# A change to a kernel

A Trainium2 kernel in raw Bass. Each change is traced through the code before it is run; then its result is given, and at the end why.

## The inputs

From the reference program:

~~~python
D_MODEL = 1024
BATCH = 1
SEQ = 512
DEPTH = 2
N_MIXERS = 2
N_SGU_LAYERS = (DEPTH + 1) // 2
N_SWA_LAYERS = DEPTH // 2
CHUNK = 128
SGU_WIDTH = 2 * D_MODEL
SGU_GROUPS = 16
SGU_GROUP_DIM = SGU_WIDTH // SGU_GROUPS
HEAD_DIM = 64
N_HEADS = D_MODEL // HEAD_DIM
N_KV_HEADS = 4
KV_GROUP = N_HEADS // N_KV_HEADS
WINDOW = 128
BLOCK = WINDOW
REL_BUCKETS = 32
REL_MAX_DIST = 128
D_FF = 2816
CONV_WIDTH = 3
EPS = 1e-6
kernel_name = "hybrid_sgu_swa_convffn"
_drawn_inputs = setup_inputs
def setup_inputs(seed: int = 0) -> dict:
    key = jax.random.key(seed)
    ks = jax.random.split(key, 20)
    f32 = jnp.float32
    nrm = lambda k, shape, scale: jax.random.normal(k, shape, f32) * scale
    return {
        "x": nrm(ks[0], (BATCH, SEQ, D_MODEL), 1.0),
        "mix_norm": 1.0 + nrm(ks[1], (DEPTH, D_MODEL), 0.05),
        "ffn_norm": 1.0 + nrm(ks[2], (DEPTH, D_MODEL), 0.05),
        "sgu_w_in": nrm(ks[3], (N_SGU_LAYERS, D_MODEL, 2 * SGU_WIDTH), D_MODEL ** -0.5),
        "sgu_v_gain": 1.0 + nrm(ks[4], (N_SGU_LAYERS, SGU_WIDTH), 0.05),
        "sgu_w_s": nrm(ks[5], (N_SGU_LAYERS, SGU_GROUPS, CHUNK, CHUNK), CHUNK ** -0.5),
        "sgu_b_s": 1.0 + nrm(ks[6], (N_SGU_LAYERS, SGU_GROUPS, CHUNK), 0.05),
        "sgu_w_out": nrm(ks[7], (N_SGU_LAYERS, SGU_WIDTH, D_MODEL), SGU_WIDTH ** -0.5),
        "attn_w_qkv": nrm(ks[8], (N_SWA_LAYERS, D_MODEL, (N_HEADS + 2 * N_KV_HEADS) * HEAD_DIM), D_MODEL ** -0.5),
        "attn_q_gain": 1.0 + nrm(ks[9], (N_SWA_LAYERS, HEAD_DIM), 0.05),
        "attn_k_gain": 1.0 + nrm(ks[10], (N_SWA_LAYERS, HEAD_DIM), 0.05),
        "attn_sinks": nrm(ks[11], (N_SWA_LAYERS, N_HEADS), 0.5),
        "attn_w_o": nrm(ks[12], (N_SWA_LAYERS, N_HEADS * HEAD_DIM, D_MODEL), (N_HEADS * HEAD_DIM) ** -0.5),
        "rel_bias": nrm(ks[13], (REL_BUCKETS, N_HEADS), 0.5),
        "ffn_w_up": nrm(ks[14], (DEPTH, D_MODEL, 2 * D_FF), D_MODEL ** -0.5),
        "ffn_conv_w": nrm(ks[15], (DEPTH, CONV_WIDTH, 2 * D_FF), CONV_WIDTH ** -0.5),
        "ffn_conv_b": nrm(ks[16], (DEPTH, 2 * D_FF), 0.02),
        "ffn_w_down": nrm(ks[17], (DEPTH, D_FF, D_MODEL), D_FF ** -0.5),
    }
def setup_inputs(seed=0):
    import zlib
    import numpy as np
    out = dict(_drawn_inputs(seed))
    spreads = {}
    factors = {'sgu_v_gain': 2.731,
     'attn_q_gain': 8.0,
     'attn_k_gain': 8.0,
     'attn_sinks': 64.0,
     'ffn_conv_b': 3.251}
    for name, (base, spread) in spreads.items():
        noise = np.random.default_rng([zlib.crc32(name.encode()), seed]).standard_normal(out[name].shape)
        drawn = base * np.exp(spread * noise) if base else spread * noise
        out[name] = __import__('jax').numpy.asarray(drawn.astype(out[name].dtype))
    for name, factor in factors.items():
        out[name] = (out[name] * factor).astype(out[name].dtype)
    return out
~~~

## The kernel

This version passes the check below. Parts that the changes do not touch are left out, as marked.

~~~python
import math
from contextlib import ExitStack
import numpy as np
import concourse.bass as bass
from concourse import mybir
F32 = mybir.dt.float32
F32R = mybir.dt.float32r
ALU = mybir.AluOpType
ACT = mybir.ActivationFunctionType
AX_X = mybir.AxisListType.X
P = 128
D_MODEL = 1024
SEQ = 512
KT = D_MODEL // P
TT = SEQ // P
GROUPS = 16
HEADS = 16
KV_HEADS = 4
HD = 64
D_FF = 2816
PAIRS = D_FF // P
BUCKETS = 32
MAX_DIST = 128
EPS = 1e-6
MASKED = -1e30
CHUNK = 1024
C_V = 0
C_U = C_V + 16
C_OUT = C_U + 16
C_UP0 = C_OUT + 2 * KT
C_DN0 = C_UP0 + 2 * PAIRS
C_KV = C_DN0 + 3 * KT
C_Q = C_KV + 4
C_WO = C_Q + KT
C_UP1 = C_WO + KT
C_DN1 = C_UP1 + 2 * PAIRS
CHUNKS = C_DN1 + 3 * KT
RING = 4
RAW = 2
AHEAD = 3
G_V, G_U, G_UP0, G_KV, G_UP1 = 0, 16, 32, 76, 80
A_S, A_OUT, A_DN0, A_WO, A_DN1 = 0, 16, 24, 32, 40
MISC = 7
B_S, B_T, B_O, B_Q = 0, 2, 4, 6
PC_MIX, PC_FFN, PC_VG, PC_CONV = 0, 2 * KT, 4 * KT, 4 * KT + GROUPS
PC_ALL = PC_CONV + 2 * 2 * PAIRS * 4
PR_QG, PR_KG, PR_SINK, PR_ALL = 0, HD, 2 * HD, 2 * HD + HEADS
SLOT_Q, SLOT_K, SLOT_V, SLOT_P = 0, 8, 12, 15
P_RING = 4
S_RING = 3
UNITS = KT * TT
Q_EARLY = 3
WO_STEP = 24
STEPS = WO_STEP + 16
WARM_UP = 24
LAG_T, LAG_PV, LAG_O = 3, 5, 6
def rolled(eng, n, body):
    body(0, True, n == 1)
    if n > 3:
        with eng.Fori(1, n - 1) as i:
            body(i, False, False)
    else:
        for i in range(1, n - 1):
            body(i, False, False)
    if n > 1:
        body(n - 1, False, True)
def build(nc, x_t, stream, cols, rows, ws_t, b_s, rel, onehot, masked, out_t):
    ctx = ExitStack()
    with ctx:
        def sb(name, shape, dt=F32):
            return ctx.enter_context(nc.sbuf_tensor(name, shape, dt))
        def sem(name):
            return ctx.enter_context(nc.semaphore(name))
        ps = ctx.enter_context(nc.psum_tensor("ps", [P, 8, 512], F32))
        h = sb("h", [P, KT, SEQ])
        hn_h = sb("hn_h", [P, KT, SEQ], F32R)
        hn_l = sb("hn_l", [P, KT, SEQ], F32R)
        act_h = sb("act_h", [P, PAIRS, SEQ], F32R)
        act_l = sb("act_l", [P, PAIRS, SEQ], F32R)
        raw = sb("raw", [P, RAW, CHUNK])
        w_h = sb("w_h", [P, RING, CHUNK], F32R)
        w_l = sb("w_l", [P, RING, CHUNK], F32R)
        work = sb("work", [P, 5632])
        r_row = sb("r_row", [P, SEQ])
# ... lines 85 to 118 left out
        kv = work[:, 0:2048].rearrange("p (t n) -> p t n", t=TT)
        kv_sq = work[:, 2048:2560].rearrange("p (r n) -> p r n", r=2)
        q_sq = r_row
        line_sb = soft[0:HEADS, :, :].rearrange("p a b -> p (a b)")
        k_n = work[:, 3584:4608].rearrange("p (t n) -> p t n", t=TT)
        rel_sb = work[0:BUCKETS, 0:HEADS]
        onehot_sb = work[0:BUCKETS, 512:896]
        masked_sb = work[0:HEADS, 1024:1408]
        v_h = act_h[:, SLOT_V:SLOT_V + 3, :].rearrange("p s n -> p (s n)")
        v_l = act_l[:, SLOT_V:SLOT_V + 3, :].rearrange("p s n -> p (s n)")
        def v_parts(v, t):
            return v[:, t * 384:(t + 1) * 384].rearrange("p (c z d) -> p c z d", c=2, z=3)[:, :, 0:3:2, :]
        def v_zeros(v):
            return v.rearrange("p (m z d) -> p m z d", m=2 * TT, z=3)[:, :, 1, :]
        lines = nc.dram_tensor("rel_lines", (HEADS, P, 384), F32, kind="Internal").ap()
        params_landed = sem("params_landed")
        rows_landed = sem("rows_landed")
        rel_landed = sem("rel_landed")
        x_landed = [sem(f"x_landed{d}") for d in range(KT)]
        raw_landed = [sem(f"raw_landed{s}") for s in range(RAW)]
        ws_landed = [sem(f"ws_landed{s}") for s in range(4)]
        b_landed = [sem(f"b_landed{s}") for s in range(4)]
        lines_stored = sem("lines_stored")
        bias_landed = [sem(f"bias_landed{c}") for c in range(2)]
        out_stored = sem("out_stored")
        hi_split = sem("hi_split")
        lo_split = sem("lo_split")
        chunk_used = sem("chunk_used")
        main_free = sem("main_free")
        out_free = sem("out_free")
        consts_zeroed = sem("consts_zeroed")
        consts_ready = sem("consts_ready")
        halves_ready = sem("halves_ready")
        table_loaded = sem("table_loaded")
        warmed = sem("warmed")
        gains_ready = sem("gains_ready")
        lines_summed = sem("lines_summed")
        lines_ready = sem("lines_ready")
        pads_zeroed = sem("pads_zeroed")
        hn_hi = sem("hn_hi")
        hn_lo = sem("hn_lo")
        squared = sem("squared")
        sq_added = sem("sq_added")
        col_summed = sem("col_summed")
        mean_ready = sem("mean_ready")
        r_ready = sem("r_ready")
        diag_ready = sem("diag_ready")
        row_spread = sem("row_spread")
        row_ready = sem("row_ready")
        v_full = sem("v_full")
        v_gelu = sem("v_gelu")
        v_squared = sem("v_squared")
        v_hi = sem("v_hi")
        v_lo = sem("v_lo")
        v_sum = sem("v_sum")
# ... lines 174 to 210 left out
        wo_first = sem("wo_first")
        q_summed = sem("q_summed")
        rx_ready = sem("rx_ready")
        q_scaled = sem("q_scaled")
        q_mean = sem("q_mean")
        q_pow = sem("q_pow")
        rq_ready = sem("rq_ready")
        s_full = sem("s_full")
        s_biased = sem("s_biased")
        s_max = sem("s_max")
        m_ready = sem("m_ready")
        sink_off = sem("sink_off")
        p_exp = sem("p_exp")
        sink_exp = sem("sink_exp")
        den = sem("den")
        rden = sem("rden")
        p_scaled = sem("p_scaled")
        p_turned = sem("p_turned")
        p_hi = sem("p_hi")
        p_lo = sem("p_lo")
        o_full = sem("o_full")
        o_hi = sem("o_hi")
        o_lo = sem("o_lo")
        block = ctx.enter_context(nc.Block())
        def operand_blocks(kb):
            return slice(kb * P, (kb + 1) * P)
        def filler_chunk(u):
            if u < 0 or u % 4 or u >= STEPS or 4 * (KT - Q_EARLY) <= u < WO_STEP:
                return None
            return C_Q + Q_EARLY + u // 4 if u < WO_STEP else C_WO + (u - WO_STEP) // 4
        def unit(u):
            return 2 * (u // 8) + u % 2, 2 * (u // 4 % 2) + u % 4 // 2
        def quad(x, q):
            n = q % 2 * 2 * P
            return x[:, 2 * (q // 2):2 * (q // 2) + 2, n:n + 2 * P].rearrange("p i (n q) -> p i n q", n=2)
        def quad_bank(q):
            return ps[:, B_O + q % 2, :].rearrange("p (n i q) -> p i n q", n=2, i=2)
        def settle(eng):
            eng.wait_ge(params_landed, 16)
        @block.sync
        def _(sp):
            def load(c, slot, again):
                if again:
                    sp.wait_ge(lo_split, c - RAW + 1)
                sp.dma_start(raw[:, slot, :], stream[c]).then_inc(raw_landed[slot], 16)
            sp.dma_start(colp[:], cols).then_inc(params_landed, 16)
            for d in range(KT):
                if d % 3 == 0 and d // 3 < RAW:
                    load(d // 3, d // 3, False)
                sp.dma_start(h[:, d, :], x_t[d]).then_inc(x_landed[d], 16)
            sp.dma_start(rowp[:], rows.partition_broadcast(P)).then_inc(rows_landed, 16)
            with sp.Fori(1, CHUNKS // RAW) as i:
                for k in range(RAW):
                    load(RAW * i + k, k, True)
            for d in range(KT):
                sp.wait_ge(out_free, A_DN1 + d + 1)
                sp.dma_start(out_t[d], h[:, d, :]).then_inc(out_stored, 16)
            sp.wait_ge(out_stored, 16 * KT)
        @block.gpsimd
        def _(pool):
# ... lines 271 to 280 left out
            def root(n_sem, n, dst, width, done):
                pool.wait_ge(n_sem, n)
                pool.tensor_tensor(dst, mean[:, 0:width], half_neg[:, 0:width], ALU.pow)\
                    .then_inc(done, 1)
            root(mean_ready, 1, r_col[:], TT, r_ready)
            def fetch(g, s, again):
                if again:
                    pool.wait_ge(wr_scaled, g - 3)
                    pool.wait_ge(out_free, A_S + g - 3)
                pool.dma_start(ring_w[:, s, :], ws_t[g]).then_inc(ws_landed[s], 16)
                pool.dma_start(ring_b[:, s, :], b_s[g].partition_broadcast(P)).then_inc(b_landed[s], 16)
            def mask(g, s, turn):
                pool.wait_ge(ws_landed[s], 16 * (turn + 1))
                settle(pool)
                pool.affine_select(out=ring_w[:, s, :], in_=ring_w[:, s, :], compare_op=ALU.is_ge, fill=0.0,
                                   base=0, pattern=[[1, P]], channel_multiplier=-1).then_inc(ws_masked, 1)
# ... lines 297 to 304 left out
            for i in range(1, GROUPS // 4):
                for s in range(4):
                    fetch(4 * i + s, s, True)
                    mask(4 * i + s, s, i)
            root(mean_ready, 2, r_col[:], TT, r_ready)
            root(mean_ready, 3, r_col[:], TT, r_ready)
            pool.wait_ge(chunk_used, C_KV)
            pool.wait_ge(r_ready, 3)
            pads = [act[rows_, SLOT_K + x:SLOT_K + 4:2, :] for act in (act_h, act_l)
                    for x, rows_ in ((0, slice(HD, P)), (1, slice(0, HD)))]
            for i, part in enumerate([*pads, v_zeros(v_h), v_zeros(v_l)]):
                pool.memset(part.bitcast(F32), 0.0).then_inc(padded, 1)
                pool.wait_ge(padded, i + 1)
            root(k_mean, 1, r_k[:], TT * KV_HEADS, rk_ready)
            def q_root(j):
                part = slice(8 * j, 8 * j + 8)
                pool.wait_ge(q_mean, j + 1)
                pool.tensor_tensor(r_q[:, part], mean[:, part], half_neg[:, 0:8], ALU.pow).then_inc(q_pow, 1)
            q_root(0)
            q_root(1)
            pool.wait_ge(lo_split, C_Q + Q_EARLY + AHEAD)
            for u in range(STEPS + 1):
                if u % 4 == 1 and u // 4 + 2 < KT:
                    jq = u // 4 + 2
                    pool.wait_ge(q_hi, jq + 1)
                    pool.wait_ge(q_copied, jq - 1)
                    pool.tensor_tensor(act_l[:, SLOT_Q + jq, :], q_plain[:],
                                       act_h[:, SLOT_Q + jq, :].bitcast(F32), ALU.subtract).then_inc(q_split, 1)
                if 1 <= u < UNITS + 1:
                    w = u - 1
                    first_key = P if unit(w)[1] == 0 else 0
                    pool.wait_ge(rden, w + 1)
                    for x in range(2):
                        part = at_s[:, w % S_RING, x, first_key:]
                        pool.tensor_scalar(part, part, soft[:, 5, 2 * w + x:2 * w + x + 1], 1.0, ALU.mult,
                                           ALU.mult).then_inc(p_scaled, 1)
                if u % 4 == 3 and u // 4 + 2 < KT:
                    q_root(u // 4 + 2)
                back = 2 if u < WO_STEP else 1
                if filler_chunk(u - back) is not None:
                    c = filler_chunk(u - back) + AHEAD
                    pool.wait_ge(hi_split, c + 1)
                    pool.tensor_tensor(w_l[:, c % RING, :], raw[:, c % RAW, :], w_h[:, c % RING, :].bitcast(F32),
                                       ALU.subtract).then_inc(lo_split, 1)
            for d in range(KT):
                pool.wait_ge(squared, KT * 3 + d + 1)
                if d == 0:
                    pool.tensor_copy(sq_sum, sq).then_inc(sq_added, 1)
                else:
                    pool.wait_ge(sq_added, KT * 3 + d)
                    pool.tensor_tensor(sq_sum, sq_sum, sq, ALU.add).then_inc(sq_added, 1)
            root(mean_ready, 4, r_col[:], TT, r_ready)
        @block.scalar
        def _(act):
            def tick(c, slot):
                if isinstance(c, int) and c + AHEAD >= CHUNKS:
                    return
                split(c + AHEAD, (slot + AHEAD) % RING, True)
            def split(c, slot, again):
                act.wait_ge(raw_landed[slot % RAW], 16 * (c // RAW + 1) if isinstance(c, int)
                            else (c - slot % RAW) * (16 // RAW) + 16)
                if again and not (isinstance(c, int) and c < RING):
                    act.wait_ge(chunk_used, c - RING + 1)
                act.activation(w_h[:, slot, :], raw[:, slot % RAW, :], ACT.Copy).then_inc(hi_split, 1)
            def spread_hi(n, d, gain, ready, count, first):
                if not first:
                    act.wait_ge(sq_added, KT * n + d)
                act.wait_ge(ready, count)
                settle(act)
                act.activation(hn_h[:, d, :], h[:, d, :], ACT.Copy, scale=gain).then_inc(hn_hi, 1)
                act.activation(sq, h[:, d, :], ACT.Square).then_inc(squared, 1)
            def project(n, base, a_base, chunks, gain_col):
                per = {3: 4, 2: 2, 1: 4}[chunks]
                def body(i, first, last):
                    for dd in range(per):
                        d = i * per + dd
                        for k in range(chunks):
                            tick(base + (i * per + dd) * chunks + k, (dd * chunks + k) % RING)
                        if n < 4:
                            spread_hi(n, d, colp[:, gain_col + d:gain_col + d + 1] if isinstance(d, int)
                                      else colp[:, bass.ds(gain_col + d, 1)], out_free, a_base + d + 1,
                                      first and dd == 0)
                rolled(act, KT // per, body)
            def ffn(layer, base, g_base):
                def body(i, first, last):
                    for k in range(4):
# ... lines 391 to 393 left out
                        pair = PAIRS * layer + 2 * i + k // 2
                        if k % 2 == 0 and not (first and k == 0):
                            pp = 2 * i + k // 2 - 1
                            act.wait_ge(prod, pair)
                            settle(act)
                            act.activation(act_h[:, pp, :], ff_p[:, (k // 2 + 1) % 2, :], ACT.Copy)\
                                .then_inc(prod_hi, 1)
                        if not (first and k < 2):
                            tick(base + tile, k)
                        if k % 2 == 1:
                            act.wait_ge(conv_2, n)
                            act.activation(ff_c[:, k - 1, :], ff_c[:, k - 1, :], ACT.Silu)\
                                .then_inc(silu_done, 1)
                        act.wait_ge(main_free, g + 1)
                        if not (first and layer == 0):
                            act.wait_ge(prod, pair - 1)
                        settle(act)
                        pc = PC_CONV + 4 * (44 * layer + tile)
                        act.activation(ff_c[:, k, :], ff_a[:, k % 2, 2:514], ACT.Identity,
                                       bias=colp[:, bass.ds(pc + 3, 1)], scale=colp[:, bass.ds(pc + 2, 1)])\
                            .then_inc(conv_0, 1)
                tick(base, 0)
                tick(base + 1, 1)
                rolled(act, PAIRS // 2, body)
                act.wait_ge(prod, PAIRS * (layer + 1))
                act.activation(act_h[:, PAIRS - 1, :], ff_p[:, 1, :], ACT.Copy).then_inc(prod_hi, 1)
            act.wait_ge(consts_ready, 1)
            act.activation(ones_r[:], ones[:, 0:1], ACT.Copy).then_inc(table_loaded, 1)
            act.wait_ge(params_landed, 16)
            for d in range(KT):
                if d % 3 == 0 and d // 3 < RAW:
                    split(d // 3, d // 3, False)
                act.wait_ge(x_landed[d], 16)
                act.activation(hn_h[:, d, :], h[:, d, :], ACT.Copy, scale=colp[:, PC_MIX + d:PC_MIX + d + 1])\
                    .then_inc(hn_hi, 1)
            for d in range(KT):
                if d == 2:
                    split(2, 2, False)
                if d >= 2:
                    act.wait_ge(sq_added, d - 1)
                act.activation(sq_start[d % 2], h[:, d, :], ACT.Square).then_inc(squared, 1)
            def v_block(j, first, last):
                for q in range(4):
                    tick(C_V + 4 * j + q, q)
                for t in range(TT):
                    u = 4 * j + t
                    act.wait_ge(main_free, G_V + u + 1)
                    if not (first and t < 2):
                        act.wait_ge(v_lo, u - 1)
                    act.activation(sg_u[:, t % 2, :], sg_a[:, t % 2, :], ACT.Gelu).then_inc(v_gelu, 1)
                    act.wait_ge(v_gelu, u + 1)
                    settle(act)
                    act.activation(sg_w[:, 0, :], sg_u[:, t % 2, :], ACT.Square,
                                   accum_out=v_sq[:, t, bass.ds(j, 1)]).then_inc(v_squared, 1)
                    act.activation(act_h[:, bass.ds(4 * j, 4), t * P:(t + 1) * P],
                                   sg_u[:, t % 2, :].rearrange("p (g d) -> p g d", g=4), ACT.Copy)\
                        .then_inc(v_hi, 1)
                    act.wait_ge(v_squared, u + 1)
            rolled(act, 4, v_block)
            def wr_part(g, par):
                act.wait_ge(wr_scaled, g + 1)
                if not (isinstance(g, int) and g < 2):
                    act.wait_ge(mix_full, g - 1)
                act.activation(act_h[:, 16 + par, :], sg_w[:, par, :], ACT.Copy).then_inc(wr_hi, 1)
            def gate_hi(g):
                act.wait_ge(gated, g + 1)
                settle(act)
                act.activation(act_h[:, g, :], sg_s, ACT.Copy).then_inc(gated_hi, 1)
            wr_part(0, 0)
            def u_block(i, first, last):
                for k in range(4):
                    g = 4 * i + k
                    tick(C_U + g, k)
                    act.wait_ge(main_free, G_U + g + 1)
                    if not (first and k < 2):
                        act.wait_ge(gated, g - 1)
                    act.activation(sg_u[:, k % 2, :], sg_a[:, k % 2, :], ACT.Gelu).then_inc(u_gelu, 1)
                    if not (last and k == 3):
                        wr_part(g + 1, (k + 1) % 2)
                    if not (first and k == 0):
                        gate_hi(g - 1)
            rolled(act, GROUPS // 4, u_block)
# ... lines 476 to 479 left out
            for q in range(4):
                tick(C_KV + q, q)
            act.wait_ge(padded, 6)
            for t in range(TT):
# ... lines 484 to 489 left out
            def q_part(j):
                act.wait_ge(chunk_used, C_Q + j + 1)
                act.activation(act_h[:, SLOT_Q + j, :], ps[:, B_Q + j % 2, :], ACT.Copy).then_inc(q_hi, 1)
                if j >= 2:
                    act.wait_ge(q_split, j)
                    act.activation(q_plain[:], ps[:, B_Q + j % 2, :], ACT.Copy).then_inc(q_copied, 1)
                if j >= 1:
                    act.wait_ge(q_summed, j)
                act.activation(q_sq[:], ps[:, B_Q + j % 2, :], ACT.Square).then_inc(q_squared, 1)
            def load_bias(c):
                heads = slice(8 * c, 8 * c + 8)
                act.dma_start(at_bias[:, heads, :],
                              bass.AP(lines.tensor, P - 1 + c * 8 * P * 384, [[383, P], [P * 384, 8], [1, 256]]))\
                    .then_inc(bias_landed[c], 16)
            tick(C_Q, 0)
            q_part(0)
            tick(C_Q + 1, 1)
            q_part(1)
            act.wait_ge(lines_stored, 16)
# ... lines 509 to 511 left out
            for c in range(2):
                act.wait_ge(k_turned, 4 * c + 4)
                for x in range(2):
                    part = slice(x * HD, (x + 1) * HD)
                    act.activation(act_h[part, SLOT_K + 2 * c + x, :], ps[part, B_O + c, :], ACT.Copy)\
                        .then_inc(kt_hi, 1)
            load_bias(1)
            tick(C_Q + 2, 2)
            def attend(u):
# ... lines 521 to 538 left out
                if w % 4 == 3 and 0 <= w < UNITS:
                    act.wait_ge(o_full, w // 2 + 1)
                    act.activation(quad(act_h, w // 4), quad_bank(w // 4), ACT.Copy).then_inc(o_hi, 1)
                if u % 4 == 0 and u // 4 + 2 < KT:
                    q_part(u // 4 + 2)
# ... lines 544 to 554 left out
        def _(dve):
            def tick(c, slot):
                if isinstance(c, int) and c + AHEAD >= CHUNKS:
                    return
                split(c + AHEAD, (slot + AHEAD) % RING)
            def split(c, slot):
                dve.wait_ge(hi_split, c + 1)
                dve.tensor_tensor(w_l[:, slot, :], raw[:, slot % RAW, :], w_h[:, slot, :].bitcast(F32),
                                  ALU.subtract).then_inc(lo_split, 1)
            def gain_lo(n, d, gain):
                dve.wait_ge(hn_hi, KT * n + d + 1)
                dve.scalar_tensor_tensor(out=hn_l[:, d, :], in0=h[:, d, :], scalar=gain,
                                         in1=hn_h[:, d, :].bitcast(F32), op0=ALU.mult, op1=ALU.subtract)\
                    .then_inc(hn_lo, 1)
            def add_squares(n, d, first, squares):
                dve.wait_ge(squared, KT * n + d + 1)
                if first:
                    dve.tensor_copy(sq_sum, squares).then_inc(sq_added, 1)
                else:
                    dve.wait_ge(sq_added, KT * n + d)
                    dve.tensor_tensor(sq_sum, sq_sum, squares, ALU.add).then_inc(sq_added, 1)
            def spread_lo(n, d, gain, first):
                gain_lo(n, d, gain)
                add_squares(n, d, first, sq)
# ... lines 579 to 595 left out
                def body(i, first, last):
                    for dd in range(per):
                        d = i * per + dd
                        for k in range(chunks):
                            tick(base + (i * per + dd) * chunks + k, (dd * chunks + k) % RING)
                        dve.wait_ge(chunk_used, base + (d + 1) * chunks)
                        dve.tensor_tensor(h[:, d, :], ps[:, 4 + dd % 2, :], h[:, d, :], ALU.add)\
                            .then_inc(out_free, 1)
                        if n < 4:
                            dve.wait_ge(out_free, a_base + d + 1)
                            spread_lo(n, d, colp[:, bass.ds(gain_col + d, 1)], first and dd == 0)
                rolled(dve, KT // per, body)
            def ffn(layer, base, g_base):
                def product_lo(pair, pp, par):
                    dve.wait_ge(prod_hi, pair + 1)
                    dve.tensor_tensor(act_l[:, pp, :], ff_p[:, par, :], act_h[:, pp, :].bitcast(F32),
                                      ALU.subtract).then_inc(prod_lo, 1)
                def body(i, first, last):
                    for k in range(4):
# ... lines 615 to 667 left out
            def v_lo_part(j, t):
                u = 4 * j + t
                dve.wait_ge(v_hi, u + 1)
                dve.tensor_tensor(act_l[:, bass.ds(4 * j, 4), t * P:(t + 1) * P],
                                  sg_u[:, t % 2, :].rearrange("p (g d) -> p g d", g=4),
                                  act_h[:, bass.ds(4 * j, 4), t * P:(t + 1) * P].bitcast(F32),
                                  ALU.subtract).then_inc(v_lo, 1)
            def v_block(j, first, last):
                for q in range(3):
                    if not (first and q < 2):
                        tick(C_V + 4 * j + q, q)
                for t in range(TT):
                    if t == 2:
                        tick(C_V + 4 * j + 3, 3)
                    u = 4 * j + t
                    if t < TT - 1:
                        dve.wait_ge(v_full, 3 * j + t + 1)
                    else:
                        dve.wait_ge(chunk_used, C_V + 4 * j + 4)
                    if not (first and t < 2):
                        dve.wait_ge(v_gelu, u - 1)
                    dve.tensor_scalar(sg_a[:, t % 2, :], ps[:, t, :], r_col[:, t:t + 1], None, ALU.mult)\
                        .then_inc(main_free, 1)
                    if t >= 1:
                        v_lo_part(j, t - 1)
                v_lo_part(j, TT - 1)
# ... lines 694 to 700 left out
            def wr_scale(g, par, slot):
                dve.wait_ge(ws_masked, g + 1)
                if not (isinstance(g, int) and g < 2):
                    dve.wait_ge(wr_lo, g - 1)
                dve.tensor_tensor(sg_w[:, par, :].rearrange("p (c t) -> p c t", c=TT),
                                  ring_w[:, slot, :].unsqueeze(1).broadcast_to([P, TT, P]),
                                  r_v[:].unsqueeze(2).broadcast_to([P, TT, P]), ALU.mult)\
                    .then_inc(wr_scaled, 1)
            def wr_part(g, par):
                dve.wait_ge(wr_hi, g + 1)
                dve.tensor_tensor(act_l[:, 16 + par, :], sg_w[:, par, :], act_h[:, 16 + par, :].bitcast(F32),
                                  ALU.subtract).then_inc(wr_lo, 1)
            def mix(g, par, slot, turn):
                dve.wait_ge(mix_full, g + 1)
# ... lines 715 to 725 left out
            def gate_lo(g):
                dve.wait_ge(gated_hi, g + 1)
                dve.tensor_tensor(act_l[:, g, :], sg_s, act_h[:, g, :].bitcast(F32), ALU.subtract)\
                    .then_inc(gated_lo, 1)
# ... lines 730 to 753 left out
            def q_lo(j):
                dve.wait_ge(q_squared, j + 1)
                dve.tensor_tensor(act_l[:, SLOT_Q + j, :], ps[:, B_Q + j % 2, :],
                                  act_h[:, SLOT_Q + j, :].bitcast(F32), ALU.subtract).then_inc(q_split, 1)
            finish_norm(2, C_KV, None)
            dve.tensor_tensor(r2_col[:], r_col[:], r_col[:], ALU.mult).then_inc(rx_ready, 1)
            dve.tensor_scalar(r8_col[:], r_col[:], HD ** -0.5, None, ALU.mult).then_inc(rx_ready, 1)
            for q in range(1, 4):
                tick(C_KV + q, q)
# ... lines 763 to 776 left out
            for t in range(TT):
                dve.wait_ge(vv_hi, t + 1)
                dve.tensor_tensor(v_parts(v_l, t), kv[:, t, 256:512].rearrange("p (c x d) -> p c x d", c=2, x=2),
                                  v_parts(v_h, t).bitcast(F32), ALU.subtract).then_inc(vv_lo, 1)
            tick(C_Q, 0)
            q_lo(0)
# ... lines 783 to 792 left out
            def q_means(j):
                part = slice(8 * j, 8 * j + 8)
                two = lambda x: x.rearrange("p (t x) -> p t x", t=TT)
                dve.wait_ge(q_summed, j + 1)
                dve.wait_ge(rx_ready, 2)
                dve.tensor_tensor(two(r_q[:, part]), two(ps[:, B_Q + j % 2, 0:8]),
                                  r2_col[:].unsqueeze(2).broadcast_to([P, TT, 2]), ALU.mult).then_inc(q_scaled, 1)
                dve.wait_ge(q_scaled, j + 1)
                dve.tensor_scalar(mean[:, part], r_q[:, part], 1.0 / HD, EPS, ALU.mult, ALU.add)\
                    .then_inc(q_mean, 1)
            def q_factors(j):
                part = slice(8 * j, 8 * j + 8)
                two = lambda x: x.rearrange("p (t x) -> p t x", t=TT)
                dve.wait_ge(q_pow, j + 1)
                dve.tensor_tensor(two(r_q[:, part]), two(r_q[:, part]),
                                  r8_col[:].unsqueeze(2).broadcast_to([P, TT, 2]), ALU.mult).then_inc(rq_ready, 1)
# ... lines 809 to 821 left out
            def attend(u):
# ... lines 823 to 827 left out
                if late >= 0 and late % 2 == 1:
                    d = late // 2
                    if d % 2:
                        dve.wait_ge(chunk_used, C_WO + d // 2 + 1)
                    else:
                        dve.wait_ge(wo_half, d // 2 + 1)
                    dve.tensor_tensor(h[:, d, :], ps[:, B_Q + d % 2, :], h[:, d, :], ALU.add)\
                        .then_inc(wo_added, 1)
                if u < UNITS:
                    j, n = unit(u)
                    first_key = P if n == 0 else 0
                    if n == 0:
                        dve.wait_ge(rq_ready, j + 1)
                        dve.wait_ge(bias_landed[j // 4], 16)
                    dve.wait_ge(s_full, u + 1)
                    if u >= S_RING:
                        dve.wait_ge(p_turned, u - S_RING + 1)
# ... lines 845 to 880 left out
                if w % 4 == 3 and 0 <= w < UNITS:
                    dve.wait_ge(o_hi, w // 4 + 1)
                    dve.tensor_tensor(quad(act_l, w // 4), quad_bank(w // 4), quad(act_h, w // 4).bitcast(F32),
                                      ALU.subtract).then_inc(o_lo, 1)
            for u in range(STEPS + 1):
                attend(u)
            dve.wait_ge(lo_split, C_WO + 4 + AHEAD)
            dve.wait_ge(wo_added, KT)
            for d in range(KT + 1):
                if d < KT:
                    if d % 2 == 0:
                        dve.wait_ge(wo_first, d // 2 + 1)
                    else:
                        dve.wait_ge(chunk_used, C_WO + 4 + d // 2 + 1)
                    dve.tensor_tensor(h[:, d, :], ps[:, 4 + d % 2, :], h[:, d, :], ALU.add).then_inc(out_free, 1)
                if d >= 1:
# ... lines 897 to 902 left out
        def _(pe):
            def mm3(dst, stat_h, stat_l, mov_h, mov_l, start, stop):
                pe.matmul(dst, stat_h, mov_h, start=start, stop=False)
                pe.matmul(dst, stat_h, mov_l, start=False, stop=False)
                return pe.matmul(dst, stat_l, mov_h, start=False, stop=stop)
            def norm_sums(n):
                pe.wait_ge(sq_added, KT * (n + 1))
                for t in range(TT):
                    m = pe.matmul(ps[:, MISC, t:t + 1], sq_sum[:, t * P:(t + 1) * P], ones[:, 0:1],
                                  start=True, stop=True)
                m.then_inc(col_summed, 1)
            def norm_row(row):
                pe.wait_ge(diag_ready, row + 1)
                pe.matmul(ps[:, MISC, :], ones[:], sq, start=True, stop=True).then_inc(row_spread, 1)
            def tile_chunk(c, slot, bank, n, wait_tiles):
                pe.wait_ge(lo_split, c + 1)
                for k in range(KT):
                    if wait_tiles:
                        pe.wait_ge(hn_lo, KT * n + k + 1)
                    b = operand_blocks(k)
                    m = mm3(ps[:, bank, :], w_h[:, slot, b], w_l[:, slot, b], hn_h[:, k, :], hn_l[:, k, :],
                            k == 0, k == KT - 1)
                m.then_inc(chunk_used, 1)
            def token_chunk(c, q, full, wait_bank, wait_tiles, n, between=None):
                pe.wait_ge(lo_split, c + 1)
                for t in range(TT):
                    if wait_bank is not None and q == 0:
                        pe.wait_ge(main_free, wait_bank + t)
                    for kk in range(2):
# ... lines 932 to 946 left out
            def project(base, a_base, chunks, tiles, slot0, ready, r_base, per_tile):
                per = {3: 4, 2: 2, 1: 4}[chunks]
                def body(i, first, last):
                    for dd in range(per):
# ... lines 951 to 953 left out
                        for part in range(chunks):
                            c = base + (i * per + dd) * chunks + part
                            slot = (dd * chunks + part) % RING
                            pe.wait_ge(lo_split, c + 1)
                            for k in range(8 * part, min(8 * part + 8, tiles)):
                                if first and dd == 0:
# ... lines 960 to 966 left out
            def ffn_up(n, base, g_base):
                def body(i, first, last):
                    for k in range(4):
                        pe.wait_ge(main_free, g_base + 4 * i + k - 3)
                        tile_chunk(base + 4 * i + k, k, k, n, first and k == 0)
                        if first and k == 0:
                            norm_sums(n)
                        if first and k == 1:
                            norm_row((n + 1) // 2)
                rolled(pe, PAIRS // 2, body)
            pe.wait_ge(consts_ready, 1)
            for i in range(WARM_UP):
                m = pe.matmul(ps[:, MISC, 0:P], ones[:], ones[:], start=True, stop=True)
            m.then_inc(warmed, 1)
            def v_block(j, first, last):
                for q in range(4):
                    token_chunk(C_V + 4 * j + q, q, v_full, None if first else G_V + 4 * j - 3, first, 0)
            def v_first():
                token_chunk(C_V, 0, v_full, None, True, 0)
                pe.wait_ge(rel_landed, 16 * 3)
                pe.matmul(ps[0:HEADS, 6, 0:384], rel_sb, onehot_sb, start=True, stop=True)\
                    .then_inc(lines_summed, 1)
                pe.wait_ge(consts_ready, 3)
                token_chunk(C_V + 1, 1, v_full, None, True, 0)
                token_chunk(C_V + 2, 2, v_full, None, True, 0, lambda t: norm_sums(0) if t == 1 else None)
                token_chunk(C_V + 3, 3, v_full, None, True, 0, lambda t: norm_row(0) if t == 0 else None)
            v_first()
            with pe.Fori(1, 4) as j:
                v_block(j, False, False)
            def spatial(g):
                pe.wait_ge(wr_lo, g + 1)
                if g >= 2:
                    pe.wait_ge(out_free, A_S + g - 1)
                for c in range(TT):
                    t = slice(c * P, (c + 1) * P)
                    m = mm3(ps[:, 4 + g % 2, t], act_h[:, g, t], act_l[:, g, t],
                            act_h[:, 16 + g % 2, t], act_l[:, 16 + g % 2, t], True, True)
                m.then_inc(mix_full, 1)
            for g in range(GROUPS):
# ... lines 1006 to 1015 left out
            for q in range(4):
                token_chunk(C_KV + q, q, kv_full, G_KV - 3, True, 2)
                if q == 0:
                    norm_sums(2)
            def q_sums(j):
                pe.wait_ge(q_squared, j + 1)
                if j < 2:
                    pe.wait_ge(q_split, j + 1)
                else:
                    pe.wait_ge(q_copied, j - 1)
                for t in range(TT):
                    m = pe.matmul(ps[:, B_Q + j % 2, 2 * t:2 * t + 2], q_sq[:, t * P:(t + 1) * P],
                                  halves[:], start=True, stop=True)
                m.then_inc(q_summed, 1)
            def q_quarter(j, q):
                c = C_Q + j
                if q == 0:
                    pe.wait_ge(lo_split, c + 1)
                    if j == 1:
                        pe.wait_ge(mean_ready, 3)
                    elif j >= 2:
                        pe.wait_ge(q_scaled, j - 1)
                for k in (2 * q, 2 * q + 1):
                    b = operand_blocks(k)
                    m = mm3(ps[:, B_Q + j % 2, :], w_h[:, c % RING, b], w_l[:, c % RING, b], hn_h[:, k, :],
                            hn_l[:, k, :], k == 0, k == KT - 1)
                if q == 3:
                    m.then_inc(chunk_used, 1)
            def wo_quarter(w):
                c, d = C_WO + w // 4, w // 2
                if w == 0:
                    pe.wait_ge(o_lo, 4)
                    pe.wait_ge(q_scaled, KT)
                if w % 4 == 0:
                    pe.wait_ge(lo_split, c + 1)
                if w % 2 == 0 and d >= 2:
                    pe.wait_ge(wo_added, d - 1)
                for k in (2 * (w % 2), 2 * (w % 2) + 1):
                    b = operand_blocks(4 * (d % 2) + k)
                    m = mm3(ps[:, B_Q + d % 2, :], w_h[:, c % RING, b], w_l[:, c % RING, b], act_h[:, k, :],
                            act_l[:, k, :], k == 0, k == 3)
                if w % 2 == 1:
                    m.then_inc(chunk_used if d % 2 else wo_half, 1)
            def turn_k(c):
                for t in range(TT):
                    pe.wait_ge(k_normed, t + 1)
                    pe.transpose(ps[:, B_O + c, t * P:(t + 1) * P], k_n[:, t, c * P:(c + 1) * P], ident[:])\
                        .then_inc(k_turned, 1)
            pe.wait_ge(halves_ready, 3)
            for q in range(4):
                q_quarter(0, q)
            for q in range(4):
                q_quarter(1, q)
            q_sums(0)
            q_quarter(2, 0)
            q_quarter(2, 1)
            pe.wait_ge(out_free, A_DN0 + KT)
            turn_k(0)
            turn_k(1)
            q_quarter(2, 2)
            q_quarter(2, 3)
            q_sums(1)
            def attend(u):
                if u % 4 == 3 and u // 4 + 2 < KT:
                    q_sums(u // 4 + 2)
                w = u - LAG_T
                if 0 <= w < UNITS:
                    pe.wait_ge(p_scaled, 2 * w + 2)
                    if w >= 2:
                        pe.wait_ge(p_lo, w - 1)
                    for half in range(1 if unit(w)[1] == 0 else 0, 2):
                        for x in range(2):
                            m = pe.transpose(ps[:, B_T + w % 2, (2 * half + x) * P:(2 * half + x + 1) * P],
                                             at_s[:, w % S_RING, x, half * P:(half + 1) * P], ident[:])
                    m.then_inc(p_turned, 1)
                if u < UNITS:
                    j, n = unit(u)
                    if u == 0:
                        pe.wait_ge(kt_lo, 4)
                        pe.wait_ge(padded, 4)
                    if n == 0:
                        pe.wait_ge(q_split, j + 1)
                    if u >= 2:
                        pe.wait_ge(s_biased, 2 * u - 2)
                    first_key = P if n == 0 else 0
                    keys = slice((n - 1) * P + first_key, (n + 1) * P)
                    q = slice(n * P, (n + 1) * P)
                    for x in range(2):
                        k_slot = SLOT_K + 2 * (j // 4) + x
                        m = mm3(ps[:, B_S + u % 2, x * 256 + first_key:(x + 1) * 256], act_h[:, j, q], act_l[:, j, q],
                                act_h[:, k_slot, keys], act_l[:, k_slot, keys], True, True)
                    m.then_inc(s_full, 1)
                w = u - LAG_PV
                if w % 2 == 1 and 0 <= w < UNITS:
                    j, n = unit(w)
                    if w % 4 == 1 and w >= 8:
                        pe.wait_ge(o_lo, w // 4 - 1)
                    pe.wait_ge(p_lo, w + 1)
                    if w == 1:
                        pe.wait_ge(vv_lo, TT)
                    slot = SLOT_P + (w - 1) % P_RING
                    terms = [(half, x) for half in ([1] if n == 0 else [0, 1]) for x in range(2)]
                    for half, x in terms:
                        v = (n - 1 + half) * 384 + j // 4 * 192 + x * HD
                        pt = slice(half * 256 + x * P, half * 256 + (x + 1) * P)
                        m = mm3(ps[:, B_O + w // 4 % 2, n % 2 * 256:n % 2 * 256 + 256], v_h[:, v:v + P],
                                v_l[:, v:v + P], act_h[:, slot:slot + 2, pt], act_l[:, slot:slot + 2, pt],
                                (half, x) == terms[0], (half, x) == terms[-1])
                    m.then_inc(o_full, 1)
                if u < 4 * (KT - Q_EARLY):
                    q_quarter(u // 4 + Q_EARLY, u % 4)
                elif u >= WO_STEP:
                    wo_quarter(u - WO_STEP)
            for u in range(STEPS):
                attend(u)
            for j in range(KT // 2):
                c = C_WO + 4 + j
                pe.wait_ge(lo_split, c + 1)
                for d in (2 * j, 2 * j + 1):
                    if d >= 2:
                        pe.wait_ge(out_free, A_WO + d - 1)
                    for k in range(4):
                        if d == 0:
                            pe.wait_ge(o_lo, KT)
                        b = operand_blocks(4 * (d % 2) + k)
                        m = mm3(ps[:, 4 + d % 2, :], w_h[:, j, b], w_l[:, j, b], act_h[:, 4 + k, :],
                                act_l[:, 4 + k, :], k == 0, k == 3)
                    m.then_inc(wo_first if d % 2 == 0 else chunk_used, 1)
            ffn_up(3, C_UP1, G_UP1)
            project(C_DN1, A_DN1, 3, PAIRS, 0, prod_lo, PAIRS, 1)
def bucket_of_distance():
    n = np.arange(MAX_DIST)
    exact = BUCKETS // 2
    large = exact + (np.log(np.maximum(n, 1).astype(np.float32) / exact)
                     / math.log(MAX_DIST / exact) * (BUCKETS - exact)).astype(np.int32)
    return np.where(n < exact, n, np.minimum(large, BUCKETS - 1))
def constants():
    onehot = np.zeros((BUCKETS, 384), np.float32)
    masked = np.full((HEADS, 384), MASKED, np.float32)
    for dist, b in enumerate(bucket_of_distance()):
        onehot[b, 255 - dist] = 1.0
        masked[:, 255 - dist] = 0.0
    return onehot, masked
def kernel(**inputs):
    import concourse.bacc as bacc
    from concourse.bass_utils import run_bass_kernel_spmd
    a = {k: np.asarray(v) for k, v in inputs.items()}
    def by_tile(w):
        k, n = w.shape
        blocks = w.reshape(k // P, P, n // P, P).transpose(2, 1, 0, 3)
        parts = []
        for tile in blocks:
            for lo in range(0, k // P, 8):
                part = tile[:, lo:lo + 8].reshape(P, -1)
                parts.append(np.pad(part, ((0, 0), (0, CHUNK - part.shape[1]))))
        return np.stack(parts)
    def by_token(w):
        n = w.shape[1]
        return w.reshape(4, 2, P, n // 512, 512).transpose(3, 0, 2, 1, 4).reshape(-1, P, CHUNK)
    def by_halves(w):
        return w.reshape(2, 4, P, 4, 2, P).transpose(0, 3, 2, 4, 1, 5).reshape(-1, P, CHUNK)
    def pairs(w, axis):
        w = np.moveaxis(w, axis, -1)
        w = w.reshape(w.shape[:-1] + (2, PAIRS, P))
        w = np.swapaxes(w, -3, -2)
        return np.moveaxis(w.reshape(w.shape[:-3] + (2 * PAIRS * P,)), -1, axis)
    heads = np.arange(HEADS).reshape(2, 2, 4).transpose(0, 2, 1).reshape(-1)
    w_in = a["sgu_w_in"][0]
# ... lines 1184 to 1210 left out
    args = [nc.dram_tensor(k, v.shape, F32, kind="ExternalInput").ap() for k, v in arrays.items()]
    args.append(nc.dram_tensor("out_t", (KT, P, SEQ), F32, kind="ExternalOutput").ap())
# ... lines 1213 to 1216 left out
~~~

## The check

Each version is built for the chip and then run in the instruction-level simulator with its race detector on. The run must end, and the outputs must be finite and agree with the reference within bounds. A version can fail by a data race, a semaphore race, a deadlock, NaN or inf, wrong values, a read of memory that it has not written, or a refusal by the build. The simulator fills memory that was never written with NaN and refuses most reads of bytes that still belong to an earlier tile. The race detector takes semaphore waits and drains, with what follows from them, as order. Queue order serves between TensorE's matmuls and transposes, except in the row-tile case below; on another engine it does not order a compute instruction's write after an earlier compute instruction's read, whatever the distance. It also counts as data races, when nothing orders them, two engines on one PSUM bank and 32-partition quadrant, reads included; two matmuls from different row tiles of one tiling mode into one bank and quadrant; and two Pool instructions in which different Q7 cores both read or both write the same 16 partitions, the cores being counted from each operand's start partition. A wait on an engine's compute instruction covers its earlier compute instructions. Most reads of SBUF or PSUM bytes last written under another tensor's name are refused, padding included.

## Change 1, to the kernel above

~~~diff
--- before.py
+++ after.py
@@ -50,7 +50,7 @@
 S_RING = 3
 UNITS = KT * TT
 Q_EARLY = 3
-WO_STEP = 24
+WO_STEP = 22
 STEPS = WO_STEP + 16
 WARM_UP = 24
 LAG_T, LAG_PV, LAG_O = 3, 5, 6
@@ -143,6 +143,7 @@
         out_stored = sem("out_stored")
         hi_split = sem("hi_split")
         lo_split = sem("lo_split")
+        lo_half = sem("lo_half")
         chunk_used = sem("chunk_used")
         main_free = sem("main_free")
         out_free = sem("out_free")
@@ -235,9 +236,11 @@
         def operand_blocks(kb):
             return slice(kb * P, (kb + 1) * P)
         def filler_chunk(u):
-            if u < 0 or u % 4 or u >= STEPS or 4 * (KT - Q_EARLY) <= u < WO_STEP:
-                return None
-            return C_Q + Q_EARLY + u // 4 if u < WO_STEP else C_WO + (u - WO_STEP) // 4
+            if 0 <= u < 4 * (KT - Q_EARLY) and u % 4 == 0:
+                return C_Q + Q_EARLY + u // 4
+            if WO_STEP <= u < STEPS and (u - WO_STEP) % 4 == 0:
+                return C_WO + (u - WO_STEP) // 4
+            return None
         def unit(u):
             return 2 * (u // 8) + u % 2, 2 * (u // 4 % 2) + u % 4 // 2
         def quad(x, q):
@@ -340,12 +343,14 @@
                                            ALU.mult).then_inc(p_scaled, 1)
                 if u % 4 == 3 and u // 4 + 2 < KT:
                     q_root(u // 4 + 2)
-                back = 2 if u < WO_STEP else 1
-                if filler_chunk(u - back) is not None:
-                    c = filler_chunk(u - back) + AHEAD
-                    pool.wait_ge(hi_split, c + 1)
-                    pool.tensor_tensor(w_l[:, c % RING, :], raw[:, c % RAW, :], w_h[:, c % RING, :].bitcast(F32),
-                                       ALU.subtract).then_inc(lo_split, 1)
+                for half in range(2):
+                    if filler_chunk(u - 1 - half) is not None:
+                        c = filler_chunk(u - 1 - half) + AHEAD
+                        pool.wait_ge(hi_split, c + 1)
+                        part = slice(half * CHUNK // 2, (half + 1) * CHUNK // 2)
+                        pool.tensor_tensor(w_l[:, c % RING, part], raw[:, c % RAW, part],
+                                           w_h[:, c % RING, part].bitcast(F32), ALU.subtract)\
+                            .then_inc(lo_split if half else lo_half, 1)
             for d in range(KT):
                 pool.wait_ge(squared, KT * 3 + d + 1)
                 if d == 0:
@@ -433,9 +438,11 @@
                     act.wait_ge(sq_added, d - 1)
                 act.activation(sq_start[d % 2], h[:, d, :], ACT.Square).then_inc(squared, 1)
             def v_block(j, first, last):
-                for q in range(4):
+                for q in range(3):
                     tick(C_V + 4 * j + q, q)
                 for t in range(TT):
+                    if t == 2:
+                        tick(C_V + 4 * j + 3, 3)
                     u = 4 * j + t
                     act.wait_ge(main_free, G_V + u + 1)
                     if not (first and t < 2):
@@ -1045,7 +1052,8 @@
                 c, d = C_WO + w // 4, w // 2
                 if w == 0:
                     pe.wait_ge(o_lo, 4)
-                    pe.wait_ge(q_scaled, KT)
+                if w in (0, 2):
+                    pe.wait_ge(q_scaled, KT - 1 + w // 2)
                 if w % 4 == 0:
                     pe.wait_ge(lo_split, c + 1)
                 if w % 2 == 0 and d >= 2:
@@ -1100,11 +1108,10 @@
                     first_key = P if n == 0 else 0
                     keys = slice((n - 1) * P + first_key, (n + 1) * P)
                     q = slice(n * P, (n + 1) * P)
-                    for x in range(2):
-                        k_slot = SLOT_K + 2 * (j // 4) + x
-                        m = mm3(ps[:, B_S + u % 2, x * 256 + first_key:(x + 1) * 256], act_h[:, j, q], act_l[:, j, q],
-                                act_h[:, k_slot, keys], act_l[:, k_slot, keys], True, True)
-                    m.then_inc(s_full, 1)
+                    k_slot = SLOT_K + 2 * (j // 4)
+                    mm3(ps[:, B_S + u % 2, :].rearrange("p (x k) -> p x k", x=2)[:, :, first_key:],
+                        act_h[:, j, q], act_l[:, j, q], act_h[:, k_slot:k_slot + 2, keys],
+                        act_l[:, k_slot:k_slot + 2, keys], True, True).then_inc(s_full, 1)
                 w = u - LAG_PV
                 if w % 2 == 1 and 0 <= w < UNITS:
                     j, n = unit(w)
~~~

### Trace

1. The hunks in order.
- `WO_STEP` 24 → 22, so `STEPS` 40 → 38; this moves w_o quarters and the chunk fillers.
- New semaphore `lo_half`.
- `filler_chunk` rewritten; Q fillers for `u < 20`, w_o fillers at 22, 26, 30, 34.
- Pool: low split of a ring chunk done in two 512-column halves, at filler+1 and filler+2; `w_l`, `raw`, `w_h`, `lo_half`, `lo_split`.
- Scalar `v_block`: the fourth `tick` moves to `t == 2`; `hi_split`, `w_h`.
- PE `wo_quarter`: `q_scaled` wait becomes 7 at w = 0 and 8 at w = 2; banks 6 and 7.
- PE scores: two `mm3` calls per unit become one with a 3-D output; banks 0 and 1.

2. Filler numbers. C_Q = 120 and C_WO = 128. Q fillers: u = 0, 4, 8, 12, 16 give chunks 123..127, so split chunks c = 126..130. The w_o fillers at 22, 26, 30, 34 give 128..131, so c = 131..134. No chunk is skipped or repeated. Old code gave the same list at 24, 28, 32, 36. The last half falls at u = 36, inside `range(STEPS + 1)` = 0..38. The vector engine then waits `lo_split >= C_WO + 4 + AHEAD` = 135, which is chunk 134. Closed.

3. Can both halves of different chunks meet in one Pool step, or come in the wrong order? Half 0 needs u-1 to be a filler and half 1 needs u-2; fillers are at least 4 apart (16 to 22 is 6). Halves therefore alternate. `part` is 0:512, then 512:1024. `c % RING` and `c % RAW` are the same in both, so all of `w_l` slot c is written before `lo_split` rises.

4. Does a reader of `lo_split` cover half 0, which signals only `lo_half`? Half 0 is an earlier Pool compute instruction, and the check says a wait on an engine's compute instruction covers its earlier compute instructions. PE's `pe.wait_ge(lo_split, c + 1)` and sync's `sp.wait_ge(lo_split, c - RAW + 1)` both get that cover. Nothing waits on `lo_half`, so no wait on it can be met wrongly. Both halves cover all 128 partitions, so each core keeps to its own.

5. Is `w_l` free at filler+1? Pool waits `hi_split >= c + 1`; the scalar split before it waits `chunk_used >= c - 3`. For c = 126 that is chunk 122 used, before PE's attend loop. For c = 131, chunk 127 used: `q_quarter(7, 3)` at PE u = 19. For c = 132, chunk 128 used: w = 3, PE u = 25. Closed.

6. Does the earlier Pool wait close a cycle in the Q phase? At u = 1 Pool waits `hi_split >= 127`. Raw chunk 126 needs `lo_split >= 125`, already granted by Pool's own wait for C_Q + 6 = 126. Pool has issued `p_scaled` for unit 0 before that wait, and of Pool's signals in this loop PE u = 3 needs only that. The scalar call for this split is in left-out lines of `attend`; even two steps after the filler, the scalar and PE steps up to f+2 need `p_scaled` only through unit f-1 for transposes (`LAG_T` = 3). For j >= 3, `q_part(j)` needs `q_split` = j, given by Pool three steps earlier. No cycle in the printed lines.

7. `v_block` on the scalar engine. First trip: splits of 3, 4, 5, then t = 0, 1, then split of 6. PE's block 0 consumes chunks 0..3 only. Split 6 waits `chunk_used >= 3`, already implied by `main_free` 1, since bank 0 is full only in chunk 3. The vector engine waits for `hi_split` 7 at its own t = 2, after issuing `main_free` for t = 0, 1 and `v_lo_part(j, 0)`. Scalar t = 0, 1 need `main_free` 4j+1, 4j+2 and `v_lo` 4j-1, 4j, all issued by then. Middle trip j = 2: c = 14, slot 2, `raw_landed[0]` threshold 14*8+16 = 128, the eighth load of slot 0 (0, 2, ..., 14). Last trip: c = 18, followed by `tick(C_U)` giving 19. Order kept, no deadlock.

8. `wo_quarter` at w = 0, PE u = 22, bank 6. Its last Q user is j = 6: copied and squared by scalar, covered by `q_sums(6)` waiting `q_squared` 7; the sums are read by `q_means(6)`, whose reading instruction raises `q_scaled` to 7. The wait for 7 is exact. Chunk 7 sits in bank 7, and `q_sums(7)` runs at PE u = 23 in bank 7 only. w = 2 at u = 24 waits for 8 before writing bank 7. Row d = 2 returns to bank 6 at w = 4 behind `wo_added` 1. No bank conflict.

9. Are the operands ready at u = 22? `o_lo >= 4` covers quads 0..3, meaning slots 0..3 over all tokens, exactly the `k` range read. PV for unit 15 is at PE u = 20; the evacuation, with `LAG_O` 6, falls at u = 21. Weight chunk 128 was split from the filler at u = 8. Chunks 129, 130, 131 are needed at u = 26, 30, 34 and finished at Pool 14, 18, 24.

10. Cycle with the vector engine? `late` is set in left-out lines, and its name cannot be pinned from the print. If it is u - `WO_STEP`, the vector step 23 waits `wo_half` 1 from PE u = 23, which needs `p_scaled` 42, `p_lo` 19 and `s_biased` 44, all units of earlier steps; it does not need `q_scaled` 8. PE u = 24 needs `q_scaled` 8, the same place at which the earlier version waited for it. The first row add that depends on it is late = 3, step 25. By the same pace that serves `q_quarter(4, 0)` at u = 4 with `q_scaled` 3, `q_means(7)` belongs no later than the top of step 25, and the lines before the add are the only ones that could hold it there. Closed as far as printed.

11. Tails. Units end at u = 31; PV of unit 31 is at PE u = 36 < 38; quad 7 at lag 6 is u = 37 < 39. w = 15 is u = 37. Shortening by two cuts nothing off.

12. Scores. Output: bank viewed `[P, 2, 256]`, sliced to `[P, 2, 256 - first_key]`; moving operand `[P, 2, 256]` or `[P, 2, 128]`. For n = 0: columns 128:256 and 384:512 from keys 0:128, as the two old calls wrote. For n = 3: keys 256:512, all 512 columns, which is one bank and within 512. Slots `k_slot`, `k_slot + 1` are the old x = 0, 1. The partition dimension is dim 0 in each operand.

13. Accumulation: the first matmul with start clears the bank's bits and writes all its columns; the next two add onto those same columns. The Trainium skill's PSUM page says a strided output sets bits only on the columns it addresses, and these are the columns the later two address. The single `s_full` is on the last matmul; bank reuse stays behind `s_biased >= 2u - 2`; the first use stays behind `kt_lo` 4 and `padded` 4.

14. Weighing: no fault found. The riskiest new access is the w_o write into bank 6 at PE u = 22 while chunk 7 is still in progress; it is closed by `pe.wait_ge(q_scaled, KT - 1 + w // 2)`. Remaining doubt lies in left-out `attend` lines that depend on `WO_STEP`. The forecast is a pass.

Verdict before the run: it passes the check (chance of passing: 85 in 100).

### Result

The version passed the check.

## Why change 1 passed

A near version deadlocked:

~~~text
DeadlockException: Deadlock detected!
simulate(): machine quiescent with 17 timeline(s) still parked — deadlock:
  core 0 I-1646: parked on SemWait { wait: SyncWait { sync_type: semaphore, id: 210, ant_name: Some("p_turned"), wait_mode: sem_ge_imm, wait_value: Some(21), wait_reg: None }, receive_overhead_ns: 4 }
  core 0 I-3642: parked on SemWait { wait: SyncWait { sync_type: semaphore, id: 194, ant_name: Some("q_summed"), wait_mode: sem_ge_imm, wait_value: Some(8), wait_reg: None }, receive_overhead_ns: 11 }
[cut]
~~~

From that version to this one:

~~~diff
--- before.py
+++ after.py
@@ -1053,5 +1053,6 @@
                 if w == 0:
                     pe.wait_ge(o_lo, 4)
-                    pe.wait_ge(q_scaled, KT)
+                if w in (0, 2):
+                    pe.wait_ge(q_scaled, KT - 1 + w // 2)
                 if w % 4 == 0:
                     pe.wait_ge(lo_split, c + 1)
~~~

The fragile place is `wo_quarter` at w = 0. With `WO_STEP = 22` the tensor engine reaches it at u = 22. `q_sums(j)` is issued when `u % 4 == 3` with `j = u // 4 + 2`, so `q_sums(6)` comes at u = 19 and `q_sums(7)` at u = 23. The vector engine's `q_means(7)` waits `q_summed` 8 before it can lead to `q_scaled` 8.

The near version kept `pe.wait_ge(q_scaled, KT)` at w = 0. The queue is in order, so that wait for 8 stood in front of the `q_sums(7)` it depended on. The message fits. One waiter is parked on `q_summed` 8, likely `q_means(7)`. Another is parked on `p_turned` 21, whose increment is the transpose of unit 20, also issued at u = 23. With `WO_STEP = 24` the same wait came after u = 23, and that protected it in the earlier kernel.

`pe.wait_ge(q_scaled, KT - 1 + w // 2)` asks for 7 at w = 0, which frees bank 6, used last by j = 6. It asks for 8 at w = 2, u = 24, before `wo_quarter` first writes bank 7. Each bank thus keeps its guard, and no wait precedes its own producer. The rule, that an in-order queue cannot wait on what it issues later, follows from the code and the message. No run on the chip is shown.

The trace in hindsight. The forecast was right. Step 8 decided it: it matched `q_scaled` 7 to bank 6 and 8 to bank 7, and placed `q_sums(7)` at u = 23, between the two waits. It did not say outright that waiting for 8 at u = 22 would block on a later instruction of the same queue; the near run shows this. Step 10 rested on left-out lines for `late` and for the place of `q_means(7)`, and step 6 on the unseen place of the scalar split; the pass settles that neither deadlocks in the simulator. The pass also settles the doubt that step 14 kept about `attend` lines depending on `WO_STEP`.

To carry over. When a phase is moved earlier in an in-order queue, list for each of its waits the step at which the same queue issues the instruction that the count depends on, and check that this step comes first. Where a wait guards two PSUM banks, check the count that each bank needs separately.
